# A change to a kernel

A Trainium2 kernel in raw Bass. Each change is traced through the code before it is run; then its result is given, and at the end why.

## The inputs

From the reference program:

~~~python
D_MODEL = 1024
BATCH = 1
SEQ = 512
DEPTH = 2
DEC_BATCH = 8
DEC_SEQ = 1
PAST_LEN = 4096
PAGE_SIZE = 128
N_MIX_LAYERS = (DEPTH + 1) // 2
N_CONV_LAYERS = DEPTH // 2
A_HEADS = 8
A_KV_HEADS = 2
A_GROUP = A_HEADS // A_KV_HEADS
A_HEAD_DIM = 64
WINDOW = 128
REL_BUCKETS = 32
REL_MAX_DIST = 128
B_HEADS = 4
B_DK = 64
B_DV = 128
B_CONV = 4
MLSTM_CHUNK = 64
FORGET_BIAS_LO = 3.0
FORGET_BIAS_HI = 6.0
C_WIDTH = D_MODEL
C_KERNEL = 31
N_GROUPS = 4
EXPERTS_PER_GROUP = 8
N_EXPERTS = N_GROUPS * EXPERTS_PER_GROUP
TOP_K = 2
EXPERT_FF = D_MODEL // 2
EXPERT_BLOCK = 128
EPS = 1e-6
A_Q = A_HEADS * A_HEAD_DIM
A_KV = A_KV_HEADS * A_HEAD_DIM
B_QK = B_HEADS * B_DK
B_V = B_HEADS * B_DV
MIX_WIDTH = A_Q + B_V
IN_COLS = A_Q + 2 * A_KV + 2 * B_QK + B_V + 2 * B_HEADS + B_V
SPLITS = (A_Q, A_Q + A_KV, A_Q + 2 * A_KV, A_Q + 2 * A_KV + 2 * B_QK,
          A_Q + 2 * A_KV + 2 * B_QK + B_V, A_Q + 2 * A_KV + 2 * B_QK + B_V + 2 * B_HEADS)
~~~

The reference program's inputs, by name, type and shape:

~~~text
x_prompt: float32 [1, 512, 1024]
x_sample: float32 [8, 1, 1024]
cache_win_k: float32 [1, 8, 128, 2, 64]
cache_win_v: float32 [1, 8, 128, 2, 64]
state_mlstm_c: float32 [1, 8, 4, 64, 128]
state_mlstm_n: float32 [1, 8, 4, 64]
state_mlstm_m: float32 [1, 8, 4]
state_mlstm_conv: float32 [1, 8, 3, 512]
state_conv: float32 [1, 8, 30, 1024]
norm_mix: float32 [2, 1024]
norm_ffn: float32 [2, 1024]
norm_final: float32 [1024]
rel_bias_table: float32 [32, 8]
w_in_mix: float32 [1, 1024, 2312]
b_mlstm_gates: float32 [1, 8]
w_mlstm_qk_conv: float32 [1, 4, 512]
attn_sinks: float32 [1, 8]
g_mlstm_norm: float32 [1, 512]
w_out_mix: float32 [1, 1024, 1024]
w_pw1: float32 [1, 1024, 2048]
b_pw1: float32 [1, 2048]
w_dw: float32 [1, 31, 1024]
b_dw: float32 [1, 1024]
ln_conv_g: float32 [1, 1024]
ln_conv_b: float32 [1, 1024]
w_pw2: float32 [1, 1024, 1024]
b_pw2: float32 [1, 1024]
w_router_group: float32 [2, 1024, 4]
b_router_group: float32 [2, 4]
w_router_expert: float32 [2, 4, 1024, 8]
b_router_expert: float32 [2, 4, 8]
w_expert_gate: float32 [2, 32, 1024, 512]
w_expert_up: float32 [2, 32, 1024, 512]
w_expert_down: float32 [2, 32, 512, 1024]
~~~

## The kernel

This version passes the check below. Parts that the changes do not touch are left out, as marked.

~~~python
import concourse.bass as bass
from concourse import mybir
from contextlib import ExitStack
import numpy as np
D = 1024
KT = D // 128
NP_, NS_ = 512, 8
TT = NP_ // 128
NT = TT + 1
TOK = NP_ + NS_
AH, AKV, HD, WIN = 8, 2, 64, 128
BH, DK, DV, CONV = 4, 64, 128, 4
VA = DV + 1
LCH = 128
CK = 31
NG, EG, NE, FF = 4, 8, 32, 512
# ... lines 17 to 20 left out
EPS = 1e-6
# ... lines 22 to 24 left out
NCT = 640 + 512
NCN = 136 + 512 + 512
# ... lines 27 to 58 left out
KEEP = ["ident", "before", "count", "ones", "part", "samp"]
# ... lines 60 to 66 left out
def build(nc, A, O):
# ... lines 68 to 72 left out
    with ctx:
# ... lines 74 to 98 left out
        EXP = 3 * KT * FF
        R = sb("ring", [128, 3 * EXP])
        X = sb("x", [128, NT, D])
# ... lines 102 to 105 left out
        P = ctx.enter_context(nc.psum_tensor("psum", [128, 8, 512], f32))
        SM = sb("small", [128, 256])
        def view(t, at, *dims):
            n = int(np.prod(dims))
            v = t[:, at:at + n]
            if len(dims) == 1:
                return v
            names = "abcd"[:len(dims)]
            return v.rearrange(f"p ({' '.join(names)}) -> p {' '.join(names)}",
                               **{k: d for k, d in zip(names, dims)})
# ... lines 116 to 118 left out
        ident, before, count_row, ones, part, samp = (const(n) for n in KEEP)
# ... lines 120 to 122 left out
        def rows(t):
            return NS_ if t == TT else 128
        keep_in = sem("keep_in")
        small_set = sem("small_set")
        pool_steps = sem("pool_steps")
        x_in = [sem(f"x_in{t}") for t in range(NT)]
        dve_seq, act_seq, pool_seq = sem("dve_seq"), sem("act_seq"), sem("pool_seq")
# ... lines 130 to 138 left out
        n_gain_in, n_squares, n_means, n_roots, n_h_ready, n_turned, n_copied = (
            sem(f"norm_{x}") for x in "gain_in squares means roots h_ready turned copied".split())
# ... lines 141 to 143 left out
        class Norm:
# ... lines 145 to 151 left out
            def sp(self, sp):
                sp.dma_start(self.G, self.gain.rearrange("(a d) -> a d", a=1).to_broadcast((128, D))).then_inc(n_gain_in, 16)
            def pool_store(self, pool):
                for t in range(NT):
                    pool.wait_ge(n_h_ready, self.at(t + 1, NT))
                    pool.dma_start(h_dram[t * 128:t * 128 + rows(t), :], self.HN[0:rows(t), t % 2, :]).then_inc(n_stored[t % 2], 16)
                for t in (NT - 2, NT - 1):
                    pool.wait_ge(n_stored[t % 2], self.at_store(t))
            def act(self, act, link):
# ... lines 161 to 165 left out
                nc.scalar.activation(SM[:, 16:17], part[:, 0:1], ACT.Square).then_inc(n_squares, 1)
                act.wait_ge(n_means, self.at(1, 1))
                nc.scalar.activation(SM[:, 24:24 + NT], ms, ACT.Sqrt).then_inc(n_roots, 1)
            def act_copies(self, act):
# ... lines 170 to 175 left out
                nc.scalar.activation(self.HT[:, :, NP_:TOK], P[:, 0, 0:KT * NS_].rearrange("p (k n) -> p k n", k=KT), ACT.Copy).then_inc(n_copied, 1)
            def dve(self, dve, link):
                ss, ms, rt, rr = SM[:, 0:NT], SM[:, 8:8 + NT], SM[:, 24:24 + NT], SM[:, 32:32 + NT]
                dve.wait_ge(n_squares, self.at(1, 1))
                nc.vector.tensor_scalar(ms, ss, 1.0 / D, EPS, ALU.mult, ALU.add).then_inc(n_means, 1)
# ... lines 181 to 208 left out
        WO = view(R, KT * (NCT + NCN), KT, D)
        M = {}
# ... lines 211 to 215 left out
        end = carve(R, KT * (NCT + NCN + D), qa=(4, TOK), kdup=(AKV, TOK), qkp=(4, 3 + NP_), qks=(4, NS_, CONV),
                    vaug=(NT, BH, VA), mc=(mw,), va=(NT, 136), sink=(AH,))
# ... lines 218 to 224 left out
        e1 = carve(R, 0, mix=(KT, TOK), lg=(2, 2, 256), pt=(2, 2, 128), kc=(NS_, 128), vc=(NS_, 128), scs=(NS_, 129),
                   kct=(2, 128), qb=(NS_, AH), pts=(NS_, AH))
        assert e1 <= KT * NCT, (e1, KT * NCT)
        e1b = carve(R, KT * TOK, hs=(TT, BH, DV))
        e1c = carve(R, KT * TOK, c0=(NS_, 2, VA), km=(2, 256), ew=(2, 32), hst=(32,), sq=(32,), wk=(2, 32), rc=(32,))
        assert max(e1b, e1c) <= KT * NCT
# ... lines 231 to 245 stand in the diff
        soft = [sem(f"pool_dma{i}") for i in range(SOFT)]
        lasting = [x for x in lasting if x not in soft]
        part_begins()
        by_pool = "rel_in cbuf_in sink_in wc_in sinkc_in bg_in line_stored bias_in gmr_in m0_in cv_out c0_in sm_out".split()
        E = {n: pool_sem() if n in by_pool else sem(n) for n in names}
        wi = A["w_in_mix"][0].rearrange("(k p) n -> p k n", p=128)
        def mixer_sp(sp):
            sp.dma_start(KC[:, :], A["keep"]).then_inc(keep_in, 16)
            for t in range(TT):
                sp.dma_start(X[:, t, :], A["x_prompt"][0, t * 128:(t + 1) * 128, :]).then_inc(x_in[t], 16)
            sp.dma_start(X[0:NS_, TT, :], A["x_sample"][:, 0, :]).then_inc(x_in[TT], 16)
# ... lines 257 to 264 left out
            sp.dma_start(WO, A["w_out_mix"][0].rearrange("(k p) n -> p k n", p=128)).then_inc(E["wo_in"], 16)
# ... lines 266 to 272 left out
        def mixer_pool(pool):
# ... lines 274 to 276 left out
            pool.dma_start(M["sink"], A["attn_sinks"].to_broadcast((128, AH))).then_inc(E["sink_in"], 16)
# ... lines 278 to 280 left out
            pool.dma_start(M["bg"], A["b_mlstm_gates"].to_broadcast((128, 8))).then_inc(E["bg_in"], 16)
            pool.memset(M["qkp"][:, :, 0:CONV - 1], 0.0).then_inc(E["pads_set"], 1)
            pool.wait_ge(E["line_out"], 1)
            pool.dma_start(g_dram[:, 0:128 * 385].rearrange("h (q s) -> h q s", s=385)[:, :, 0:384],
                           M["line"][0:AH, :].unsqueeze(1).to_broadcast((AH, 128, 384))).then_inc(E["line_stored"], 16)
            pool.wait_ge(E["line_stored"], 16)
            pool.memset(M["vaug"][:, :, :, DV:VA], 1.0).then_inc(E["ones_set"], 1)
# ... lines 288 to 294 left out
            pool.memset(M["qb"], 0.0).then_inc(E["qb_made"], 1)
            pool.wait_ge(E["projn_copied"], NT)
            out_dma(pool, O["p_win_v"][0, 0].rearrange("s j d -> s (j d)"), M["va"][:, TT - 1, 0:128])
            out_dma(pool, O["s_win_v"][0, :, WIN - 1].rearrange("b j d -> b (j d)"), M["va"][0:NS_, TT, 0:128])
# ... lines 299 to 304 stand in the diff
            pool.dma_start(O["p_mlstm_conv"][0, 0], M["mix"][0:3, 4, 0:512]).then_inc(E["cv_out"], 16)
            pool.dma_start(O["s_mlstm_conv"][0, :, 2, :], M["mix"][0:NS_, 5, 0:512]).then_inc(E["cv_out"], 16)
            pool.wait_ge(E["m_row"], 1)
            out_dma(pool, O["p_mlstm_m"].rearrange("a b h -> h (a b)"), M["cum"][0:BH, NP_ - 1:NP_])
            for hp in range(2):
                pool.wait_ge(E["st_new"], TT * (hp + 1))
                out_dma(pool, O["p_mlstm_c"][0, 0, 2 * hp:2 * hp + 2].rearrange("h d v -> (h d) v"), M["cst"][:, hp, 0:DV])
                out_dma(pool, O["p_mlstm_n"][0, 0, 2 * hp:2 * hp + 2].rearrange("h (d a) -> (h d) a", a=1), M["cst"][:, hp, DV:VA])
            pool.wait_ge(E["outb_turned"], TT)
            for r in range(2):
                q = slice(r * 64, r * 64 + 64)
                pool.dma_start(M["c0"][q, :, :, 0:DV].rearrange("d b p v -> d (b p) v"), A["state_mlstm_c"][0].rearrange("b (p r) d v -> r d (b p) v", r=2)[r]).then_inc(E["c0_in"], 16)
                pool.dma_start(M["c0"][q, :, :, DV:VA].rearrange("d b p v -> d (b p) v"), A["state_mlstm_n"][0].rearrange("b (p r) (d v) -> r d (b p) v", r=2, v=1)[r]).then_inc(E["c0_in"], 16)
            pool.wait_ge(E["sm_row"], 2)
            out_dma(pool, O["s_mlstm_m"][0], SM[0:NS_, 84:88])
            pool.wait_ge(E["sm_c1"], NS_)
            for r in range(2):
                q = slice(r * 64, r * 64 + 64)
                pool.dma_start(O["s_mlstm_c"][0].rearrange("b (p r) d v -> r d (b p) v", r=2)[r], M["c0"][q, :, :, 0:DV].rearrange("d b p v -> d (b p) v")).then_inc(E["sm_out"], 16)
                pool.dma_start(O["s_mlstm_n"][0].rearrange("b (p r) (d v) -> r d (b p) v", r=2, v=1)[r], M["c0"][q, :, :, DV:VA].rearrange("d b p v -> d (b p) v")).then_inc(E["sm_out"], 16)
            pool.wait_ge(E["sm_out"], 64)
            pool.wait_ge(E["cv_out"], 32)
        STEPS = [(n, p) for n in range(TT) for p in range(AH // 2)]
        GROUPS = [(t, g) for t in range(NT) for g in (0, 1)]
        def mixer_pe(pe):
# ... lines 330 to 356 left out
            def by_token(g, t, lo, hi):
                if g >= 4:
                    pe.wait_ge(E["projn_copied"], g - 3)
# ... lines 360 to 371 left out
            qa, kd, va = M["qa"], M["kdup"], M["va"]
            def score(i):
                n, p = STEPS[i]
                lo = max(n - 1, 0) * 128
# ... lines 376 to 388 left out
                        last = nc.tensor.transpose(P[:, 6, (2 * r + j) * 128:(2 * r + j + 1) * 128], M["lg"][:, i % 2, r, j * 128:(j + 1) * 128], ident)
                last.then_inc(E["pt_turned"], 1)
            def attend(i):
# ... lines 392 to 394 left out
                if i:
                    pe.wait_ge(E["att_copied"], i)
# ... lines 397 to 412 left out
            pe.wait_ge(E["qb_made"], 2)
            pe.wait_ge(E["projn_copied"], NT + len(GROUPS))
            pe.wait_ge(E["att_copied"], len(STEPS))
            for b in range(NS_):
                if b >= 2:
                    pe.wait_ge(E["sk_copied"], b - 1)
                nc.tensor.transpose(P[:, b % 2, 0:128], M["kc"][:, b, :], ident).then_inc(E["sk_turned"], 1)
# ... lines 420 to 422 left out
            pe.wait_ge(E["s_probs"], 1)
            for b in range(NS_):
                last = nc.tensor.transpose(P[:, 4, b * AH:(b + 1) * AH], M["scs"][0:AH, b, 0:128], ident[0:AH, 0:AH])
            nc.tensor.transpose(P[0:NS_, 5, 0:AH], M["scs"][0:AH, :, 128], ident[0:AH, 0:AH]).then_inc(E["s_pturned"], 1)
# ... lines 427 to 449 left out
            for t in range(TT):
                nc.tensor.transpose(P[:, 2, t * 4:t * 4 + 4], M["gg"][0:BH, t * 128:(t + 1) * 128], ident[0:BH, 0:BH])
                last = nc.tensor.transpose(P[:, 2, 16 + t * 4:20 + t * 4], M["em"][0:BH, t * 128:(t + 1) * 128], ident[0:BH, 0:BH])
            last.then_inc(E["cols_turned"], 1)
            pe.wait_ge(E["cols_copied"], 1)
            for h in range(BH):
# ... lines 456 to 462 stand in the diff
                    h, q = 2 * hp + r, slice(r * 64, r * 64 + 64)
                    for c in range(TT):
                        cs = slice(c * 128, (c + 1) * 128)
                        last = nc.tensor.matmul(P[:, 4 + h, cs], qc[q, 2 + hp, cs], qc[q, hp, cs], start=True, stop=True)
# ... lines 467 to 473 left out
                for c in range(TT):
# ... lines 475 to 484 left out
                    for r in range(2):
                        h = 2 * hp + r
                        last = nc.tensor.matmul(P[r * 64:r * 64 + 64, 4 + 2 * hp, 0:VA], M["kw"][:, c, r, :], M["vaug"][:, c, h, :], start=True, stop=True)
                    last.then_inc(E["upd_done"], 1)
            pe.wait_ge(E["outb"], 1)
            for t in range(TT):
                for h in range(BH):
# ... lines 492 to 533 stand in the diff
                pe.wait_ge(E["s_logits"], b - 1)
            nc.tensor.matmul(P[0:AH, 2 + b % 2, 0:128], M["qb"][:, b, :], M["kct"][:, b % 2, :], start=True, stop=True)
            nc.tensor.matmul(P[0:AH, 2 + b % 2, 128:129], M["qb"][:, b, :], M["kn"][:, b:b + 1], start=True, stop=True).then_inc(E["s_scored"], 1)
        def mixer_act(act):
            link = Chain(act, act_seq)
# ... lines 539 to 542 left out
            cp = lambda o, i: nc.scalar.activation(o, i, ACT.Copy)
# ... lines 544 to 563 left out
            cp(M["qks"][:, :, :, 3], s6[:, 5:9, :]).then_inc(E["projs_copied"], 1)
            for t in range(NT):
                act.wait_ge(E["projn"], t + 1)
                cp(M["va"][0:rows(t), t, :], P[0:rows(t), t % 4, 0:136]).then_inc(E["projn_copied"], 1)
            act.wait_ge(E["ones_set"], 1)
            def pt_copy(i):
# ... lines 570 to 573 left out
                cp(M["pt"][:, :, j:2, :], P[:, 6, :].rearrange("p (r j n) -> p r j n", r=2, j=2)[:, :, j:2, :]).then_inc(E["pt_copied"], 1)
            for i, (n, p) in enumerate(STEPS):
                lo = 0 if n else 128
                act.wait_ge(E["shifted"], i + 1)
                L = M["lg"][:, i % 2, :, lo:256]
                st = SM[:, 96 + 8 * (i % 2):104 + 8 * (i % 2)]
                for r in range(2):
                    nc.scalar.activation(L[:, r, :], L[:, r, :], ACT.Exp, bias=st[:, r:r + 1], accum_out=st[:, 4 + r:5 + r])
                nc.scalar.activation(st[:, 6:8], st[:, 2:4], ACT.Exp).then_inc(E["exped"], 1)
                if i:
                    pt_copy(i - 1)
                if i < len(GROUPS):
                    t, g = GROUPS[i]
                    act.wait_ge(E["projn"], NT + i + 1)
                    b, r = P[0:rows(t), (NT + i) % 4, :], rows(t)
# ... lines 589 to 600 stand in the diff
                    act.wait_ge(E["s_scored"], b - 1)
                cp(M["kct"][:, b % 2, :], P[:, b % 2, 0:128]).then_inc(E["sk_copied"], 1)
            act.wait_ge(E["s_exp"], 1)
            nc.scalar.activation(M["scs"][0:AH], M["scs"][0:AH], ACT.Exp)
            nc.scalar.activation(SM[0:AH, 128:136], SM[0:AH, 128:136], ACT.Exp).then_inc(E["s_exp"], 1)
# ... lines 606 to 609 left out
            nc.scalar.activation(M["em"][0:BH, 0:NP_], M["cum"][0:BH, 0:NP_], ACT.Exp, scale=-1.0).then_inc(E["em_made"], 1)
# ... lines 611 to 614 left out
            for h in range(BH):
                act.wait_ge(E["dw_arg"], h + 1)
                nc.scalar.activation(M["dw"][:, h % 2, :], M["dw"][:, h % 2, :], ACT.Exp, scale=-1.0).then_inc(E["dw_exp"], 1)
            act.wait_ge(E["hs_ms"], 1)
            nc.scalar.activation(SM[:, 160:176], SM[:, 160:176], ACT.Sqrt).then_inc(E["hs_rt"], 1)
            act.wait_ge(E["cv_out"], 32)
            for t in range(TT):
                act.wait_ge(E["outb_turned"], t + 1)
                cp(M["mix"][:, 4:8, t * 128:(t + 1) * 128], P[:, t, :].rearrange("p (h n) -> p h n", h=4)).then_inc(E["outb_copied"], 1)
            act.wait_ge(E["sm_row"], 1)
            link(nc.scalar.activation(SM[0:NS_, 68:72], SM[0:NS_, 68:72], ACT.Exp, scale=-1.0))
            nc.scalar.activation(SM[0:NS_, 68:72], SM[0:NS_, 68:72], ACT.Ln, bias=1.0).then_inc(E["sm_exp"], 1)
            act.wait_ge(E["sm_row"], 2)
            nc.scalar.activation(SM[0:NS_, 72:84], SM[0:NS_, 72:84], ACT.Exp).then_inc(E["sm_exp"], 1)
            act.wait_ge(E["sm_ms"], 1)
            nc.scalar.activation(M["sq"], M["sq"], ACT.Sqrt).then_inc(E["sm_ex2"], 1)
            return link.n
        def mixer_dve(dve):
            link = Chain(dve, dve_seq)
            V = nc.vector
            V.memset(SM[:, :], 0.0).then_inc(small_set, 1)
            V.memset(M["rel"][32:33, :], -BIG).then_inc(E["rel_set"], 1)
            dve.wait_ge(E["line_made"], 1)
            link(V.tensor_copy(M["line"][0:AH, :], P[0:AH, 7, 0:384]))
            V.tensor_copy(M["sbias"][0:AH, :], M["line"][0:AH, 127:256]).then_inc(E["line_out"], 1)
            norm0.dve(dve, link)
            dve.wait_ge(E["cbuf_turned"], 1)
# ... lines 642 to 648 stand in the diff
            V.tensor_tensor(va[0:NS_, TT, 128:136], va[0:NS_, TT, 128:136], M["bg"][0:NS_, :], ALU.add).then_inc(E["gates_made"], 1)
            dve.wait_ge(E["sink_in"], 16)
            dve.wait_ge(E["bias_in"], 16)
            def att_copy(i):
                n, p = STEPS[i]
                dve.wait_ge(E["att"], i + 1)
                V.tensor_copy(M["mix"][:, p, n * 128:(n + 1) * 128], P[:, 7, 0:128]).then_inc(E["att_copied"], 1)
            def conv(c):
                if c == 0:
# ... lines 658 to 660 left out
                    dve.wait_ge(E["projn"], NT + len(GROUPS))
                w, qc = M["wc"], M["qc"]
                for lo, hi, src in ((0, NP_, lambda j: M["qkp"][:, c, j:j + NP_]), (NP_, TOK, lambda j: M["qks"][:, c, :, j])):
                    link(V.tensor_scalar(qc[:, c, lo:hi], src(0), w[:, c, 0:1], None, ALU.mult))
                    for j in range(1, CONV):
                        ins = V.scalar_tensor_tensor(out=qc[:, c, lo:hi], in0=src(j), scalar=w[:, c, j:j + 1], in1=qc[:, c, lo:hi], op0=ALU.mult, op1=ALU.add)
# ... lines 667 to 680 stand in the diff
                link(V.scalar_tensor_tensor(out=L, in0=P[:, 4:6, lo:256], scalar=HD ** -0.5, in1=M["bias"][:, 2 * p:2 * p + 2, lo:256], op0=ALU.mult, op1=ALU.add))
                link(V.tensor_reduce(st[:, 0:2], L, AX, ALU.max))
# ... lines 683 to 697 stand in the diff
                for r in range(2):
                    last = V.tensor_copy(M["qb"][kv * 64:kv * 64 + 64, :, :].rearrange("p b (i r) -> p i r b", r=2)[:, 2 * kv:2 * kv + 2, r, :],
                                         qv[r * 64:r * 64 + 64, 2 * kv:2 * kv + 2, :])
            last.then_inc(E["qb_made"], 1)
            sc = M["scs"]
            for b in range(NS_):
                dve.wait_ge(E["s_scored"], b + 1)
                V.scalar_tensor_tensor(out=sc[0:AH, b, :], in0=P[0:AH, 2 + b % 2, 0:129], scalar=HD ** -0.5, in1=M["sbias"][0:AH, :],
                                       op0=ALU.mult, op1=ALU.add).then_inc(E["s_logits"], 1)
            dve.wait_ge(E["s_logits"], NS_)
# ... lines 708 to 712 left out
            V.tensor_tensor(sc[0:AH], sc[0:AH], mx.unsqueeze(2).to_broadcast((AH, NS_, 129)), ALU.subtract).then_inc(E["s_exp"], 1)
            dve.wait_ge(E["s_exp"], 2)
# ... lines 715 to 717 left out
            V.tensor_tensor(sc[0:AH], sc[0:AH], su.unsqueeze(2).to_broadcast((AH, NS_, 129)), ALU.mult).then_inc(E["s_probs"], 1)
            dve.wait_ge(E["s_pturned"], 1)
            V.tensor_copy(M["pts"], P[:, 4, 0:64].rearrange("p (b h) -> p b h", h=AH)).then_inc(E["s_pcopied"], 1)
            V.tensor_tensor(M["pm"][0:NS_], P[0:NS_, 5, 0:AH].unsqueeze(1).to_broadcast((NS_, NS_, AH)),
                            ident[0:NS_, 0:NS_].unsqueeze(2).to_broadcast((NS_, NS_, AH)), ALU.mult).then_inc(E["s_pm"], 1)
            dve.wait_ge(E["s_att"], 1)
            a6 = P[:, 6, 0:64].rearrange("p (b i r) -> p i r b", b=NS_, r=2)
            for kv in range(AKV):
# ... lines 726 to 731 stand in the diff
            V.tensor_copy(M["mix"][0:NS_, 5, 0:512], P[0:NS_, 3, :]).then_inc(E["kt_outc"], 1)
            row = lambda n: M[n][0:BH, 0:NP_]
            dve.wait_ge(E["gates_turned"], 1)
            link(V.tensor_copy(row("fg"), P[0:BH, 1, :]))
            V.scalar_tensor_tensor(out=row("ab"), in0=row("fg"), scalar=-1.0, in1=row("fg"), op0=ALU.mult, op1=ALU.max).then_inc(E["lf_abs"], 1)
# ... lines 737 to 746 left out
            for c in range(TT):
                cs, e = slice(c * 128, (c + 1) * 128), (c + 1) * 128
                link(V.tensor_tensor_scan(M["mm"][0:BH, cs], M["gg"][0:BH, cs], M["gg"][0:BH, cs], SM[0:BH, 40 + c:41 + c], ALU.max, ALU.max))
                if c < TT - 1:
# ... lines 751 to 764 stand in the diff
            qc, dw, sw, dec = M["qc"], M["dw"], M["sw"], M["dec"]
            for h in range(BH):
                q = slice(h % 2 * 64, h % 2 * 64 + 64)
                dve.wait_ge(E["bcast"], h + 1)
                V.tensor_copy(dec[q, h // 2, :], P[q, 4 + h, 127:512:128])
                V.tensor_tensor(M["qs"][:, h, :], qc[:, h // 2, 0:NP_], P[:, 4 + h, :], ALU.mult).then_inc(E["qs_made"], 1)
            dve.wait_ge(E["cols_copied"], 1)
            for hp in range(2):
# ... lines 773 to 788 left out
                for c in range(TT):
                    u = TT * hp + c
                    dve.wait_ge(E["upd_done"], u + 1)
                    C = M["cst"][:, hp, :]
# ... lines 793 to 808 left out
            hs2 = view(R, KT * NCT + 4 * TOK + TOK + TT * 128, 16, DV)
            hsf = M["hs"].rearrange("p t h v -> p (t h) v")
            link(V.tensor_tensor(hs2, hsf, hsf, ALU.mult))
            link(V.tensor_reduce(SM[:, 160:176], hs2, AX, ALU.add))
# ... lines 813 to 818 stand in the diff
                    last = V.scalar_tensor_tensor(out=M["hs"][:, c, h, :], in0=M["hs"][:, c, h, :], scalar=SM[:, 160 + j:161 + j], in1=sog[:, c, h * 128:(h + 1) * 128],
                                                  op0=ALU.mult, op1=ALU.mult)
            last.then_inc(E["outb"], 1)
            g8 = va[0:NS_, TT, 128:136]
            S8 = lambda a, b: SM[0:NS_, a:b]
# ... lines 824 to 835 left out
            for a in range(2):
                last = V.tensor_tensor(M["ew"][0:NS_, a, :].rearrange("p (b h) -> p b h", h=BH), S8(76 + 4 * a, 80 + 4 * a).unsqueeze(1).to_broadcast((NS_, NS_, BH)), eye, ALU.mult)
            last.then_inc(E["sm_w"], 1)
            dve.wait_ge(E["sm_k"], 1)
            dve.wait_ge(E["kt_outc"], 1)
            for h in range(BH):
# ... lines 842 to 849 stand in the diff
                        dve.wait_ge(E["sm_outer"], b - 1)
                    V.tensor_scalar(M["km"][0:NS_, b % 2, :], M["sg"][0:NS_, 256:512], ident[0:NS_, b:b + 1], None, ALU.mult).then_inc(E["sm_km"], 1)
                if b:
                    dve.wait_ge(E["sm_outer"], b)
                    for hp in range(2):
# ... lines 855 to 884 stand in the diff
        bf16 = mybir.dt.bfloat16
        Q = {}
        def carve_q(at, **parts):
            for n, dims in parts.items():
                Q[n] = view(AR, at, *dims)
# ... lines 890 to 918 left out
        def load_router(sp, layer):
# ... lines 920 to 923 left out
            sp.dma_start(Q["rb"][:, 0:NG], A["b_router_group"][layer:layer + 1].to_broadcast((128, NG))).then_inc(router_in, 16)
            sp.dma_start(Q["rb"][:, NG:36], A["b_router_expert"][layer:layer + 1].rearrange("a g e -> a (g e)").to_broadcast((128, NE))).then_inc(router_in, 16)
# ... lines 926 to 928 left out
        class Pass:
# ... lines 930 to 1020 left out
            def copy_y(self, eng, e, u, n, before):
                who, hf = ("y_act", 1) if eng is nc.scalar else ("y_dve", 0)
# ... lines 1023 to 1026 left out
                (nc.scalar.activation(dst, src, ACT.Copy) if hf else nc.vector.tensor_copy(dst, src)).then_inc(self.s[who], 1)
            def sigmoid(self, act, e, u, before, first=False):
# ... lines 1029 to 1031 left out
                nc.scalar.activation(Q["sg"], P[:, 2, 0:FT * CAP], ACT.Sigmoid).then_inc(self.s["sig_made"], 1)
            def hidden(self, dve, e, u, before, first=False):
                dve.wait_ge(self.s["sig_made"], self.at("sig_made", e + 1, before))
                h = Q["hid"][:, u, :]
                nc.vector.tensor_tensor(h, P[:, 2, 0:FT * CAP], Q["sg"], ALU.mult).then_inc(self.s["gs_made"], 1)
# ... lines 1037 to 1056 left out
            def move(self, pool, e, u, n, before, out):
# ... lines 1058 to 1071 left out
                else:
                    pool.indirect_dma_start(out=Q["xg"][0:CAP, u, :], out_offset=None, in_=h_dram, in_offset=off,
                                            bounds_check=TOK - 1, oob_is_err=False).then_inc(self.s[f"gathered{u}"], 16)
# ... lines 1075 to 1122 left out
        def moe_part(layer, final=False):
# ... lines 1124 to 1126 left out
            RE = {n: sem(n) for n in "logits g_arg g_exp w_arg w_exp picks ranks passes_made all_passed combined".split()}
# ... lines 1128 to 1130 left out
            if final:
                N4 = {n: sem("final_" + n) for n in "gain_in squares mean root made".split()}
            def moe_sp(sp, layer):
# ... lines 1134 to 1144 left out
                if final:
                    sp.dma_start(G_, A["norm_final"].rearrange("(a d) -> a d", a=1).to_broadcast((128, D))).then_inc(N4["gain_in"], 16)
                for t in range(NT):
                    if t >= 3:
                        sp.wait_ge(RE["combined"], t - 2)
                    for k in range(2):
                        at = k * TOK + t * 128
                        sp.dma_start((Q["yb"] if k else Q["xg"])[0:rows(t), t % 3, :], y_dram[at:at + rows(t), :]).then_inc(y_in[3 * k + t % 3], 16)
# ... lines 1153 to 1171 left out
            def moe_pe(pe, layer):
# ... lines 1173 to 1179 left out
                last.then_inc(RE["logits"], 1)
# ... lines 1181 to 1188 left out
            def moe_act(act, layer):
# ... lines 1190 to 1195 left out
                nc.scalar.activation(Q["m5"].rearrange("p a t -> p (a t)")[:, 0:4 * NT], Q["m5"].rearrange("p a t -> p (a t)")[:, 0:4 * NT], ACT.Exp).then_inc(RE["g_exp"], 1)
                act.wait_ge(RE["w_arg"], 1)
                nc.scalar.activation(Q["m5"][:, 7, :], Q["m5"][:, 7, :], ACT.Exp).then_inc(RE["w_exp"], 1)
                main_pass.middle(act, 0, main_pass.sigmoid)
                more(act, layer, lambda b: more_pass.middle(act, b, more_pass.sigmoid))
                if final:
# ... lines 1202 to 1206 left out
                    nc.scalar.activation(SM[:, 16:17], part[:, 0:1], ACT.Square).then_inc(N4["squares"], 1)
# ... lines 1208 to 1210 left out
            def moe_dve(dve, layer):
# ... lines 1212 to 1215 left out
                lg, m5, key, eq, oh1, oh2, rank = (Q[x] for x in "lg m5 key eq oh1 oh2 rank".split())
# ... lines 1217 to 1237 left out
                split = lambda v: v.rearrange("p t (g e) -> p t g e", g=NG)
# ... lines 1239 to 1334 left out
        C = {}
# ... lines 1336 to 1358 left out
        def conv_part():
# ... lines 1360 to 1372 left out
            with nc.Block() as block:
# ... lines 1374 to 1491 left out
                            last = nc.tensor.matmul(P[:, 2 + t % 2, 0:rows(t)], ones, C["sq"][:, t % 2, k, 0:rows(t)], start=(k == 0), stop=(k == CT - 1))
# ... lines 1493 to 1516 left out
                def _(act):
# ... lines 1518 to 1535 left out
                    for t in range(NT):
# ... lines 1537 to 1541 left out
                        st = C["stat"][:, t % 2, 1, 0:rows(t)]
# ... lines 1543 to 1549 left out
                def _(dve):
# ... lines 1551 to 1614 left out
                    def centre(t):
                        r, st = rows(t), C["stat"][:, t % 2]
# ... lines 1617 to 1620 left out
                    def scale(t):
                        r, st = rows(t), C["stat"][:, t % 2]
# ... lines 1623 to 1635 left out
                    def residual(g):
                        t, hf, r = g // 2, g % 2, rows(g // 2)
# ... lines 1638 to 1710 left out
~~~

## The check

Each version is built for the chip and then run in the instruction-level simulator with its race detector on. The run must end, and the outputs must be finite and agree with the reference within bounds. A version can fail by a data race, a semaphore race, a deadlock, NaN or inf, wrong values, a read of memory that it has not written, or a refusal by the build. The simulator fills memory that was never written with NaN and refuses most reads of bytes that still belong to an earlier tile.

## Change 1, to the kernel above

~~~diff
--- before.py
+++ after.py
@@ -231,15 +231,16 @@
         e2 = carve(R, KT * NCT, qc=(4, TOK), sg=(TOK,), kw=(TT, 2, 64), dw=(2, 512), sw=(2, 512), cst=(2, VA), qs=(BH, 512), gmr=(512,),
                    cols=(2, TT, BH), dec=(2, TT), wv=(4, 16))
         assert e2 <= KT * (NCT + NCN), (e2 - KT * NCT, KT * NCN)
+        M["sg4"] = view(R, KT * NCT + 4 * TOK, 4, TOK)
         carve(AR, 0, ig=(TOK,), fg=(TOK,), ab=(TOK,), lf=(TOK,), cum=(TOK,), gg=(TOK,), mm=(TOK,), em=(TOK,))
         names = """wqa_in wqk_in wva_in wg_in wv_in wog_in wo_in mc_in sink_in wc_in bg_in rel_in gmr_in cbuf_in rel_set line_made
                    line_out cv_out sinkc_in m_row line_stored bias_in cbuf_turned cbuf_copied pads_set ones_set projt projt_copied
                    projs projs_copied projn projn_copied kcache_in vcache_in scored shifted exped probs pt_turned pt_copied att
-                   att_copied conv_exp conv_in conv_q qb_made sk_turned sk_copied s_scored s_logits s_exp s_probs s_pturned
+                   att_copied conv_sig conv_in conv_q qb_made sk_turned sk_copied s_scored s_logits s_exp s_probs s_pturned
                    s_pcopied s_pm s_att gates_made gates_turned lf_abs lf_log rows_g aw_made em_made cols_turned cols_copied bcast
                    qs_made dw_arg dw_exp st_done sw_made kt_turned kw_made num_done upd_done st_new hs_ms hs_rt outb outb_turned
                    outb_copied kt_out kt_outc c0_in m0_in sm_row sm_exp sm_k sm_outer sm_c1 sm_h sm_ss sm_sqr sm_done sm_bc sm_w
-                   sm_ms sm_ex2 sm_km sm_out wout wout_added""".split()
+                   sm_ms sog_made sog_scaled sm_ex2 sm_km sm_out wout wout_added""".split()
         weight_in = {f"{n}{u}": sem(f"expert_{n}_in{u}") for n in ("gate", "up", "down") for u in range(3)}
         router_in = sem("router_in")
         act_links, dve_links = [0], [0]
@@ -299,6 +300,11 @@
             pool.wait_ge(E["projn"], NT + len(GROUPS))
             pool.dma_start(M["gmr"], A["g_mlstm_norm"].to_broadcast((128, 512))).then_inc(E["gmr_in"], 16)
             pool.dma_start(SM[0:NS_, 64:68], A["state_mlstm_m"][0]).then_inc(E["m0_in"], 16)
+            pool.wait_ge(E["gmr_in"], 16)
+            pool.wait_ge(E["sog_made"], 1)
+            for t in range(NT):
+                q = slice(0, rows(t))
+                nc.gpsimd.tensor_tensor(M["sog"][q, t, :], M["sog"][q, t, :], M["gmr"][q, :], ALU.mult).then_inc(E["sog_scaled"], 1)
             pool.wait_ge(E["kt_outc"], 1)
             out_dma(pool, O["p_win_k"][0, 0].rearrange("s j d -> s (j d)"), M["kout"])
             out_dma(pool, O["s_win_k"][0, :, WIN - 1].rearrange("b j d -> b (j d)"), M["sg"][0:NS_, 0:128])
@@ -456,7 +462,7 @@
                 nc.tensor.matmul(P[:, h, :], cat("sel")[0:BH, h * 128:(h + 1) * 128], M["mm"][0:BH, 0:NP_], start=True, stop=True)
                 nc.tensor.matmul(P[:, 4 + h, :], cat("half")[0:BH, h * 128:(h + 1) * 128], M["ab"][0:BH, 0:NP_], start=True, stop=True).then_inc(E["bcast"], 1)
             qc = M["qc"]
-            pe.wait_ge(E["conv_q"], 4)
+            pe.wait_ge(E["conv_q"], 1)
             for hp in range(2):
                 pe.wait_ge(E["qs_made"], 2 * hp + 2)
                 for r in range(2):
@@ -492,42 +498,58 @@
                     last = nc.tensor.transpose(P[:, t, h * 128:(h + 1) * 128], M["hs"][:, t, h, :], ident)
                 last.then_inc(E["outb_turned"], 1)
             pe.wait_ge(E["outb_copied"], TT)
+            pe.wait_ge(E["sog_scaled"], NT)
             for hp in range(2):
                 last = nc.tensor.transpose(P[0:NS_, 0, hp * 128:(hp + 1) * 128], qc[:, 2 + hp, NP_:TOK], ident)
             for h in range(BH):
-                last = nc.tensor.transpose(P[:, 1, h * 8:h * 8 + 8], M["sog"][0:NS_, TT, h * 128:(h + 1) * 128], ident[0:NS_, 0:NS_])
+                last = nc.tensor.transpose(P[:, 0, 256 + h * 8:264 + h * 8], M["sog"][0:NS_, TT, h * 128:(h + 1) * 128], ident[0:NS_, 0:NS_])
             last.then_inc(E["sm_k"], 1)
+            pe.wait_ge(E["wo_in"], 16)
+            def out_project(*groups):
+                for g in groups:
+                    t, hf, r = g // 2, g % 2, rows(g // 2)
+                    if g >= 4:
+                        pe.wait_ge(E["wout_added"], g - 3)
+                    for k in range(KT):
+                        last = nc.tensor.matmul(P[0:r, 4 + g % 4, :], M["mix"][:, k, t * 128:t * 128 + r], WO[:, k, hf * 512:(hf + 1) * 512], start=(k == 0), stop=(k == KT - 1))
+                    last.then_inc(E["wout"], 1)
+            def outer(*samples):
+                for b in samples:
+                    pe.wait_ge(E["sm_km"], b + 1)
+                    if b >= 2:
+                        pe.wait_ge(E["sm_c1"], b - 1)
+                    for h in range(BH):
+                        r, hp = h % 2, h // 2
+                        last = nc.tensor.matmul(P[r * 64:r * 64 + 64, 1 + b % 2, hp * VA:(hp + 1) * VA], M["km"][0:NS_, b % 2, h * 64:(h + 1) * 64],
+                                                M["vaug"][0:NS_, TT, h, :], start=True, stop=True)
+                    last.then_inc(E["sm_outer"], 1)
+            out_project(0)
             pe.wait_ge(E["sm_w"], 1)
-            nc.tensor.matmul(P[:, 2, 0:64], ones[0:NS_, :], M["ew"].rearrange("p a b -> p (a b)")[0:NS_, :], start=True, stop=True).then_inc(E["sm_bc"], 1)
-            for b in range(NS_):
-                pe.wait_ge(E["sm_km"], b + 1)
-                if b >= 2:
-                    pe.wait_ge(E["sm_c1"], b - 1)
-                for h in range(BH):
-                    r, hp = h % 2, h // 2
-                    last = nc.tensor.matmul(P[r * 64:r * 64 + 64, 4 + b % 2, hp * VA:(hp + 1) * VA], M["km"][0:NS_, b % 2, h * 64:(h + 1) * 64],
-                                            M["vaug"][0:NS_, TT, h, :], start=True, stop=True)
-                last.then_inc(E["sm_outer"], 1)
+            nc.tensor.matmul(P[:, 0, 288:352], ones[0:NS_, :], M["ew"].rearrange("p a b -> p (a b)")[0:NS_, :], start=True, stop=True).then_inc(E["sm_bc"], 1)
+            out_project(1)
+            outer(0, 1)
+            out_project(2)
+            outer(2, 3)
+            out_project(3)
+            outer(4, 5)
+            out_project(4)
+            outer(6, 7)
+            out_project(5)
             pe.wait_ge(E["sm_c1"], NS_)
             for r in range(2):
                 q = slice(r * 64, r * 64 + 64)
                 for b in range(NS_):
                     for hp in range(2):
                         j = b * BH + 2 * hp + r
-                        nc.tensor.matmul(P[:, 6 + r, j:j + 1], M["c0"][q, b, hp, 0:DV], qc[q, hp, NP_ + b:NP_ + b + 1], start=True, stop=True)
-                        last = nc.tensor.matmul(P[:, 6 + r, 64 + j:65 + j], M["c0"][q, b, hp, DV:VA].to_broadcast((64, 128)), qc[q, hp, NP_ + b:NP_ + b + 1], start=True, stop=True)
+                        nc.tensor.matmul(P[:, 1 + r, j:j + 1], M["c0"][q, b, hp, 0:DV], qc[q, hp, NP_ + b:NP_ + b + 1], start=True, stop=True)
+                        last = nc.tensor.matmul(P[:, 1 + r, 64 + j:65 + j], M["c0"][q, b, hp, DV:VA].to_broadcast((64, 128)), qc[q, hp, NP_ + b:NP_ + b + 1], start=True, stop=True)
             last.then_inc(E["sm_h"], 1)
+            out_project(6)
             pe.wait_ge(E["sm_sqr"], 1)
-            nc.tensor.matmul(P[:, 3, 0:32], ones, M["sq"], start=True, stop=True).then_inc(E["sm_ss"], 1)
-            pe.wait_ge(E["wo_in"], 16)
+            nc.tensor.matmul(P[:, 0, 352:384], ones, M["sq"], start=True, stop=True).then_inc(E["sm_ss"], 1)
+            out_project(7)
             pe.wait_ge(E["sm_done"], 1)
-            for g in range(2 * NT):
-                t, hf, r = g // 2, g % 2, rows(g // 2)
-                if g >= 4:
-                    pe.wait_ge(E["wout_added"], g - 3)
-                for k in range(KT):
-                    last = nc.tensor.matmul(P[0:r, g % 4, :], M["mix"][:, k, t * 128:t * 128 + r], WO[:, k, hf * 512:(hf + 1) * 512], start=(k == 0), stop=(k == KT - 1))
-                last.then_inc(E["wout"], 1)
+            out_project(8, 9)
         def sample_score(pe, b):
             pe.wait_ge(E["sk_copied"], b + 1)
             if b >= 2:
@@ -589,12 +611,13 @@
                     if g == 0:
                         cp(M["vaug"][0:r, t, :, 0:DV], b.rearrange("p (h v) -> p h v", h=BH)).then_inc(E["projn_copied"], 1)
                     else:
-                        nc.scalar.activation(M["sog"][0:r, t, :], b, ACT.Exp, scale=-1.0).then_inc(E["projn_copied"], 1)
-                if i in CONV_AT:
-                    c = CONV_AT.index(i)
-                    act.wait_ge(E["conv_in"], c + 1)
-                    nc.scalar.activation(M["sg"], M["qc"][:, c, :], ACT.Exp, scale=-1.0).then_inc(E["conv_exp"], 1)
+                        cp(M["sog"][0:r, t, :], b).then_inc(E["projn_copied"], 1)
             pt_copy(len(STEPS) - 1)
+            act.wait_ge(E["conv_in"], 4)
+            nc.scalar.activation(M["sg4"], M["qc"], ACT.Sigmoid).then_inc(E["conv_sig"], 1)
+            for v in (M["sog"][:, 0:TT, :], M["sog"][0:NS_, TT, :]):
+                last = nc.scalar.activation(v, v, ACT.Sigmoid)
+            last.then_inc(E["sog_made"], 1)
             for b in range(NS_):
                 act.wait_ge(E["sk_turned"], b + 1)
                 if b >= 2:
@@ -642,7 +665,7 @@
             for c in range(4):
                 last = V.tensor_copy(M["qks"][:, c, :, 0:3], P[:, 6, 128 + c * 24:152 + c * 24].rearrange("p (b j) -> p b j", j=3))
             last.then_inc(E["cbuf_copied"], 1)
-            va, sk = M["va"], M["sink"]
+            va, sk, sog = M["va"], M["sink"], M["sog"]
             dve.wait_ge(E["bg_in"], 16)
             dve.wait_ge(E["projn_copied"], NT)
             V.tensor_tensor(va[:, 0:TT, 128:136], va[:, 0:TT, 128:136], M["bg"].unsqueeze(1).to_broadcast((128, TT, 8)), ALU.add)
@@ -667,14 +690,12 @@
                         if j < CONV - 1 or hi == NP_:
                             link(ins)
                 ins.then_inc(E["conv_in"], 1)
-                dve.wait_ge(E["conv_exp"], c + 1)
-                link(V.tensor_scalar(M["sg"], M["sg"], 1.0, None, ALU.add))
-                link(V.reciprocal(M["sg"], M["sg"]))
-                V.scalar_tensor_tensor(out=qc[:, c, :], in0=qc[:, c, :], scalar=1.0 if c < 2 else DK ** -0.5, in1=M["sg"], op0=ALU.mult, op1=ALU.mult).then_inc(E["conv_q"], 1)
-            for i, (n, p) in enumerate(STEPS):
+            def step(i):
+                n, p = STEPS[i]
                 lo = 0 if n else 128
-                L = M["lg"][:, i % 2, :, lo:256]
-                st = SM[:, 96 + 8 * (i % 2):104 + 8 * (i % 2)]
+                return p, lo, M["lg"][:, i % 2, :, lo:256], SM[:, 96 + 8 * (i % 2):104 + 8 * (i % 2)]
+            def logits(i):
+                p, lo, L, st = step(i)
                 dve.wait_ge(E["scored"], i + 1)
                 if i >= 2:
                     dve.wait_ge(E["pt_turned"], i - 1)
@@ -683,15 +704,26 @@
                 link(V.tensor_tensor(st[:, 2:4], st[:, 0:2], sk[:, 2 * p:2 * p + 2], ALU.max))
                 link(V.tensor_scalar(st[:, 0:2], st[:, 2:4], -1.0, None, ALU.mult))
                 V.tensor_tensor(st[:, 2:4], sk[:, 2 * p:2 * p + 2], st[:, 0:2], ALU.add).then_inc(E["shifted"], 1)
+            logits(0)
+            for i in range(len(STEPS)):
+                ahead = i >= len(GROUPS)
+                if ahead and i + 1 < len(STEPS):
+                    logits(i + 1)
+                p, lo, L, st = step(i)
                 dve.wait_ge(E["exped"], i + 1)
                 link(V.tensor_tensor(st[:, 4:6], st[:, 4:6], st[:, 6:8], ALU.add))
                 link(V.reciprocal(st[:, 4:6], st[:, 4:6]))
                 V.tensor_tensor(L, L, st[:, 4:6].unsqueeze(2).to_broadcast((128, 2, 256 - lo)), ALU.mult).then_inc(E["probs"], 1)
                 if i:
                     att_copy(i - 1)
+                if not ahead:
+                    logits(i + 1)
                 if i in CONV_AT:
                     conv(CONV_AT.index(i))
             att_copy(len(STEPS) - 1)
+            dve.wait_ge(E["conv_sig"], 1)
+            V.tensor_tensor(M["qc"][:, 0:2, :], M["qc"][:, 0:2, :], M["sg4"][:, 0:2, :], ALU.mult)
+            V.scalar_tensor_tensor(out=M["qc"][:, 2:4, :], in0=M["qc"][:, 2:4, :], scalar=DK ** -0.5, in1=M["sg4"][:, 2:4, :], op0=ALU.mult, op1=ALU.mult).then_inc(E["conv_q"], 1)
             dve.wait_ge(E["qb_made"], 1)
             qv = M["qa"][:, :, NP_:TOK]
             for kv in range(AKV):
@@ -726,6 +758,7 @@
                 for r in range(2):
                     V.tensor_copy(M["mix"][r * 64:r * 64 + 64, 2 * kv:2 * kv + 2, NP_:TOK], a6[kv * 64:kv * 64 + 64, 2 * kv:2 * kv + 2, r, :])
             dve.wait_ge(E["kt_out"], 1)
+            dve.wait_ge(E["conv_q"], 1)
             V.tensor_copy(M["kout"], P[:, 7, 0:128])
             V.tensor_copy(M["sg"][0:NS_, 0:128], P[0:NS_, 7, 128:256])
             V.tensor_copy(M["mix"][0:3, 4, 0:512], P[0:3, 2, :])
@@ -751,14 +784,6 @@
                     link(V.tensor_tensor(SM[0:BH, 41 + c:42 + c], M["mm"][0:BH, e - 1:e], M["cum"][0:BH, e - 1:e], ALU.add))
             V.memset(SM[0:BH, 46:47], 0.0).then_inc(E["rows_g"], 1)
             V.tensor_tensor(row("cum"), row("cum"), row("mm"), ALU.add).then_inc(E["m_row"], 1)
-            dve.wait_ge(E["gmr_in"], 16)
-            sog = M["sog"]
-            link(V.tensor_scalar(sog[:, 0:TT, :], sog[:, 0:TT, :], 1.0, None, ALU.add))
-            link(V.tensor_scalar(sog[0:NS_, TT, :], sog[0:NS_, TT, :], 1.0, None, ALU.add))
-            link(V.reciprocal(sog[:, 0:TT, :], sog[:, 0:TT, :]))
-            link(V.reciprocal(sog[0:NS_, TT, :], sog[0:NS_, TT, :]))
-            V.tensor_tensor(sog[:, 0:TT, :], sog[:, 0:TT, :], M["gmr"].unsqueeze(1).to_broadcast((128, TT, 512)), ALU.mult)
-            link(V.tensor_tensor(sog[0:NS_, TT, :], sog[0:NS_, TT, :], M["gmr"][0:NS_, :], ALU.mult))
             dve.wait_ge(E["cols_turned"], 1)
             V.tensor_copy(M["cols"].rearrange("p a t h -> p (a t h)"), P[:, 2, 0:32]).then_inc(E["cols_copied"], 1)
             late = M["mc"][:, mlay["late"][0]:mlay["late"][0] + 128]
@@ -813,6 +838,7 @@
             V.tensor_scalar(SM[:, 160:176], SM[:, 160:176], 1.0 / DV, EPS, ALU.mult, ALU.add).then_inc(E["hs_ms"], 1)
             dve.wait_ge(E["hs_rt"], 1)
             link(V.reciprocal(SM[:, 160:176], SM[:, 160:176]))
+            dve.wait_ge(E["sog_scaled"], NT)
             for c in range(TT):
                 for h in range(BH):
                     j = c * BH + h
@@ -842,8 +868,12 @@
                 ins = V.tensor_scalar(M["sg"][0:NS_, 256 + h * 64:320 + h * 64], P[0:NS_, 0, h * 64:(h + 1) * 64], S8(72 + h, 73 + h), None, ALU.mult)
             link(ins)
             dve.wait_ge(E["sm_bc"], 1)
-            link(V.tensor_copy(M["wk"].rearrange("p a j -> p (a j)"), P[:, 2, 0:64]))
+            link(V.tensor_copy(M["wk"].rearrange("p a j -> p (a j)"), P[:, 0, 288:352]))
             dve.wait_ge(E["c0_in"], 64)
+            def add_out(g):
+                t, hf, r = g // 2, g % 2, rows(g // 2)
+                dve.wait_ge(E["wout"], g + 1)
+                V.tensor_tensor(X[0:r, t, hf * 512:(hf + 1) * 512], X[0:r, t, hf * 512:(hf + 1) * 512], P[0:r, 4 + g % 4, :], ALU.add).then_inc(E["wout_added"], 1)
             for b in range(NS_ + 1):
                 if b < NS_:
                     if b >= 2:
@@ -855,30 +885,33 @@
                         for r in range(2):
                             q, j = slice(r * 64, r * 64 + 64), (b - 1) * BH + 2 * hp + r
                             last = V.scalar_tensor_tensor(out=M["c0"][q, b - 1, hp, :], in0=M["c0"][q, b - 1, hp, :], scalar=M["wk"][q, 0, j:j + 1],
-                                                          in1=P[q, 4 + (b - 1) % 2, hp * VA:(hp + 1) * VA], op0=ALU.mult, op1=ALU.add)
+                                                          in1=P[q, 1 + (b - 1) % 2, hp * VA:(hp + 1) * VA], op0=ALU.mult, op1=ALU.add)
                     last.then_inc(E["sm_c1"], 1)
+                if b % 2 and b < NS_:
+                    add_out(b // 2)
+            add_out(4)
             dve.wait_ge(E["sm_h"], 1)
             par = lambda v, r: v.rearrange("p (j r) -> p r j", r=2)[:, r, :]
             for r in range(2):
-                V.tensor_tensor(par(M["rc"], r), par(P[:, 6 + r, 64:96], r), par(M["wk"][:, 1, :], r), ALU.max)
-                last = V.scalar_tensor_tensor(out=par(M["hst"], r), in0=par(P[:, 6 + r, 64:96], r), scalar=-1.0, in1=par(M["wk"][:, 1, :], r), op0=ALU.mult, op1=ALU.max)
+                V.tensor_tensor(par(M["rc"], r), par(P[:, 1 + r, 64:96], r), par(M["wk"][:, 1, :], r), ALU.max)
+                last = V.scalar_tensor_tensor(out=par(M["hst"], r), in0=par(P[:, 1 + r, 64:96], r), scalar=-1.0, in1=par(M["wk"][:, 1, :], r), op0=ALU.mult, op1=ALU.max)
             link(last)
             link(V.tensor_tensor(M["rc"], M["rc"], M["hst"], ALU.max))
             link(V.reciprocal(M["rc"], M["rc"]))
             for r in range(2):
-                last = V.tensor_tensor(par(M["hst"], r), par(P[:, 6 + r, 0:32], r), par(M["rc"], r), ALU.mult)
+                last = V.tensor_tensor(par(M["hst"], r), par(P[:, 1 + r, 0:32], r), par(M["rc"], r), ALU.mult)
             link(last)
             V.tensor_tensor(M["sq"], M["hst"], M["hst"], ALU.mult).then_inc(E["sm_sqr"], 1)
+            add_out(5)
             dve.wait_ge(E["sm_ss"], 1)
-            V.tensor_scalar(M["sq"], P[:, 3, 0:32], 1.0 / DV, EPS, ALU.mult, ALU.add).then_inc(E["sm_ms"], 1)
+            V.tensor_scalar(M["sq"], P[:, 0, 352:384], 1.0 / DV, EPS, ALU.mult, ALU.add).then_inc(E["sm_ms"], 1)
+            add_out(6)
             dve.wait_ge(E["sm_ex2"], 1)
             link(V.reciprocal(M["sq"], M["sq"]))
             link(V.tensor_tensor(M["hst"], M["hst"], M["sq"], ALU.mult))
-            V.tensor_tensor(M["mix"][:, 4:8, NP_:TOK], M["hst"].rearrange("p (b h) -> p h b", h=BH), P[:, 1, 0:32].rearrange("p (h b) -> p h b", h=BH), ALU.mult).then_inc(E["sm_done"], 1)
-            for g in range(2 * NT):
-                t, hf, r = g // 2, g % 2, rows(g // 2)
-                dve.wait_ge(E["wout"], g + 1)
-                V.tensor_tensor(X[0:r, t, hf * 512:(hf + 1) * 512], X[0:r, t, hf * 512:(hf + 1) * 512], P[0:r, g % 4, :], ALU.add).then_inc(E["wout_added"], 1)
+            V.tensor_tensor(M["mix"][:, 4:8, NP_:TOK], M["hst"].rearrange("p (b h) -> p h b", h=BH), P[:, 0, 256:288].rearrange("p (h b) -> p h b", h=BH), ALU.mult).then_inc(E["sm_done"], 1)
+            for g in range(7, 2 * NT):
+                add_out(g)
             return link.n
         CONV_AT = [11, 12, 13, 14]
         norm0 = Norm(0, A["norm_mix"][0], M["ht"], M["hn"], M["gain"], AR[:, 0:D], False, lambda e, t: e.wait_ge(x_in[t], 16))
~~~

### Trace

1. Hunks in order.
- H1: `M["sg4"]`, a (4, 520) view of R at `KT*NCT + 4*TOK`; semaphores `conv_sig`, `sog_made`, `sog_scaled`.
- H2: Pool multiplies `sog` by `gmr` per tile, increments `sog_scaled`.
- H3: PE waits `conv_q` ≥ 1 instead of 4.
- H4: PE: `sog` transposes move to `P[:,0,256:288]`, `sm_bc` to `P[:,0,288:352]`, `sm_ss` to `P[:,0,352:384]`, outer products to banks 1/2, `sm_h` to banks 1/2, output projection to banks 4..7, interleaved.
- H5: ACT copies `sog` raw; one Sigmoid into `sg4`, two on `sog`.
- H6: DVE binds `sog` early.
- H7/H8: `conv` tail removed; `logits(i)` reordered; `qc *= sg4`, `conv_q` +1.
- H9: DVE waits `conv_q` before `kout`, `sg` writes.
- H10: DVE `sog` block removed, with its `gmr_in` wait.
- H11: DVE waits `sog_scaled` ≥ 5.
- H12/H13: DVE bank reads follow H4; `add_out` interleaved.

2. `sg4` bytes. KT·NCT = 9216; `qc` is 9216..11296; `sg4` is 11296..13376. It covers `sg` (to 11816), `kw` (to 12328), `dw` (to 13352) and the head of `sw`, and ends below WO at 8·2312 = 18496. Writer: the ACT Sigmoid after `conv_in` ≥ 4, which follows DVE's `projn` ≥ 15 wait in `conv(0)`. Reader: the two DVE multiplies after `conv_sig`. The DVE writes to `sg` come behind H9's `dve.wait_ge(E["conv_q"], 1)`; later DVE writes to `dw`, `kw`, `sw` follow that wait in program order. The placement of `kout` is left out; its write also follows H9. `conv_q` sits on the second multiply; the first is the unlinked instruction before it on a FIFO engine and touches other columns. All four `qc` channels are written for 0:512 and 512:520 before `conv_in` reaches 4.

3. Attention loop, deadlock? STEPS = 16, GROUPS = 10. `logits(0)` first; i = 0..9 call `logits(i+1)` at the end (1..10); i = 10..14 call it at the start (11..15); i = 15 none. Each index once, ascending, so `shifted` counts in order. At i = 10, `logits(11)` waits `scored` ≥ 12 and `pt_turned` ≥ 10; `pt_turned` 10 needs `probs` 10, given at i = 9. Whether PE issues `score(11)` before it needs `probs` 11 is in lines left out. `logits(11)` uses `lg`/`st` slot 1, last read by step 9, whose `exped` 10 was awaited at i = 9 and whose transposes are covered by `pt_turned` ≥ 10. ACT waits `conv_in` ≥ 4 after `pt_copy(15)`; conv runs at i = 11..14, so 4 arrives; DVE's `conv_sig` wait after `att_copy(15)` is met.

4. `sog` chain. ACT copies are last issued at i = 9; the ACT waits between are on other semaphores, but `conv_in` reaches 4 only after DVE's wait for `exped` ≥ 15, which ACT compute issued after those copies raises. Pool waits `gmr_in` 16 and `sog_made` 1, SBUF operands only, legal on GpSimd; five increments give 5. Rows: 128 for t < 4, 8 for t = 4, matching what ACT wrote. DVE (H11) and PE (H4) both wait for 5. Pool's block precedes `kt_outc`, and `sog_made` does not depend on it, so no cycle.

5. Banks 4..7 for `out_project(0..3)`, which carry no `wout_added` wait. Their last DVE readers come before `outb`; PE waits `outb` earlier. `mix[:,4:8]` prompt columns are covered by `outb_copied` ≥ 4. Groups 8, 9 read sample columns after `sm_done`. Bank for g: 4,5,6,7,4,5,6,7,4,5; g = 4 waits `wout_added` ≥ 1, g = 9 waits ≥ 6.

6. Interleave for deadlock. PE: op0, bc, op1, outer 0,1, op2, outer 2,3, op3, outer 4,5, op4, outer 6,7, op5. DVE b = 1: km1, waits `sm_outer` 1, `sm_c1`=1, `add_out(0)`. b = 3: `add_out(1)`; b = 5: 2; b = 7: 3; then 4. op4 needs `wout_added` 1 (b = 1), op5 needs 2 (b = 3), op6 needs 3, op7 needs 4. `add_out(5)` after `sm_sqr`: op5 done earlier. `add_out(6)`: op6 precedes the `sm_sqr` wait. `add_out(7)` after `sm_done`: op7 precedes PE's `sm_done` wait. op8 needs 5, op9 needs 6. All are met. Banks 1/2: outer b ≥ 2 waits `sm_c1` ≥ b−1; `sm_h` writes wait `sm_c1` ≥ 8; outer 0,1 follow `outb_copied`. DVE reads bank 1 while PE writes bank 2.

7. Bank 0, `sm_bc` against the DVE reads of `P[0:NS_, 0, h*64:(h+1)*64]`. DVE order: the `ew` products, `last.then_inc(E["sm_w"], 1)`, wait `sm_k`, wait `kt_outc`, four `tensor_scalar` reads of bank 0 columns 0:256, partitions 0..7, `link(ins)`, then wait `sm_bc`. PE order: `sm_k`, `out_project(0)`, `pe.wait_ge(E["sm_w"], 1)`, matmul into `P[:, 0, 288:352]`, all 128 partitions. Is the matmul ordered after those four reads? Its only DVE-fed wait since `sm_k` is `sm_w`, incremented before the reads; `out_project(0)` has g < 4 and waits for nothing. Are the reads ordered after the matmul? DVE's `sm_bc` wait comes after them. Neither direction holds. Before the change this matmul wrote bank 2, so bank 0 had no concurrent writer. The columns are disjoint, but the Trainium skill, page "PSUM — Partial Sum Buffer", states that two engines on one bank × quadrant collide even on disjoint columns, and that guards must go by bank and quadrant. Partitions 0..7 lie in quadrant 0, which the matmul writes. An unordered TensorE write and VectorE read share bank 0, quadrant 0.

8. Other bank 0 uses. `start=True` clears bits only, so columns 0:288 keep their data. `sm_ss` writes 352:384 after `sm_sqr`, which follows the linked `wk` copy of 288:352. The read of 256:288 comes after `sm_ss` is awaited, and op8/op9 use banks 4/5. These are ordered.

9. Removed waits. `gmr_in` moved to Pool; DVE's H11 wait inherits it. `conv_exp` vanished from both engines; `conv_q` now has one increment and waiters of 1. The sigmoid replaces 1/(1+exp(−x)) with the same scale factors per channel.

10. Weighing. The sample section closes for deadlock and values. Step 3 leaves a point on unseen lines. Step 7 shows a missing order on printed lines: the `sm_bc` matmul into bank 0 against DVE's four reads of bank 0, unordered on every schedule, with both released right after `sm_w`. The forecast is a PSUM bank conflict reported as a data race; a pass follows only if the detector ignores disjoint columns of one bank.

Verdict before the run: it fails with a data race (chance of passing: 17 in 100).

### Result

The version failed with a data race.

~~~text
PsumBankConflict: PSUM bank conflict (core 0): PE WRITE(psum) and the earlier DVE READ(psum) both use PSUM bank 0, partitions 0-31, and nothing orders them: the earlier instruction is DVE instruction #379 and engine PE is only synchronized with DVE instructions through #375.
Prior Instruction I-2116 : DVE TensorScalarPtr out=[dt.float32@ring_set+11744:[[36864, 8], [1, 64]]] in=[dt.float32@psum_set+192:[[4096, 8], [1, 64]], dt.float32@small_set+75:[[256, 8], [1, 1]]] op0=AluOpType.mult reverse0=False op1=AluOpType.bypass reverse1=False apply_transpose=False is_tensor_scalar_addr=False is_scalar_tensor_tensor=False is_tensor_tensor_scan=False negate_second_output=False  update:S[dve_seq]++1
Current Instruction I-1234 :  PE Matmult wait:S[sm_w]>=1 out=[dt.float32@psum_set+288:[[4096, 128], [1, 64]]] in=[dt.float32@ring_set+6736:[[36864, 8], [1, 64]], dt.float32@keep_set+384:[[514, 8], [1, 128]]] start_tensor_calc=True stop_tensor_calc=True tile_size=(32, 128) tile_position=(0, 0)  update:S[sm_bc]++1
~~~

## Trying a fix

Step 7 found this: PE's `sm_bc` matmul (I-1234) synchronizes through DVE #375, the `sm_w` product, while #379 is the fourth bank 0 read. A repair needs separation or order; bank 3 is free after `outb_copied`, so moving the tile there adds no wait.

~~~diff
--- before.py
+++ after.py
@@ -526,5 +526,5 @@
             out_project(0)
             pe.wait_ge(E["sm_w"], 1)
-            nc.tensor.matmul(P[:, 0, 288:352], ones[0:NS_, :], M["ew"].rearrange("p a b -> p (a b)")[0:NS_, :], start=True, stop=True).then_inc(E["sm_bc"], 1)
+            nc.tensor.matmul(P[:, 3, 0:64], ones[0:NS_, :], M["ew"].rearrange("p a b -> p (a b)")[0:NS_, :], start=True, stop=True).then_inc(E["sm_bc"], 1)
             out_project(1)
             outer(0, 1)
@@ -869,5 +869,5 @@
             link(ins)
             dve.wait_ge(E["sm_bc"], 1)
-            link(V.tensor_copy(M["wk"].rearrange("p a j -> p (a j)"), P[:, 0, 288:352]))
+            link(V.tensor_copy(M["wk"].rearrange("p a j -> p (a j)"), P[:, 3, 0:64]))
             dve.wait_ge(E["c0_in"], 64)
             def add_out(g):
~~~

Bank 3 was last read by ACT's fourth `outb_copied` copy, which PE awaits, so the matmul meets no open reader; DVE's `wk` copy waits for `sm_bc`. The `sm_ss` write in bank 0 follows `sm_sqr`, hence the four reads. Banks 1, 2 and 4 to 7 have their waits, and no count changes. The risk is a later fault that the first one hid, or an unprinted use of bank 3. Chance of passing: 85 in 100.

The patched version passed the check.

The pass confirms the cause and step 8's reading that `sm_ss` may stay in bank 0; the patched version was not run on a chip. The patch cures the fault: PE no longer writes the bank that DVE is reading, no wait is added, and the interleave stays. It gives up only the packing of this tile into bank 0. Another place to mend, not run here, is `sm_w`, incremented on the last of the four reads in place of that read's `link`.

## Why change 1 failed

The rule comes from the Trainium skill, page "PSUM — Partial Sum Buffer": two engines must be ordered per bank × 32-partition quadrant, not per address. Before the change the same `sm_w` wait sufficed because the matmul wrote bank 2.

A chip would be harmed if the two overlap in time, which nothing prevents: that page reports `PSUM_COLLISION` with status 1004, and that colliding readers mostly get wrong data (not run).

The trace in hindsight. Step 7 decided it, and the forecast of a bank conflict that step 10 drew from it held. Step 8 holds too: `sm_ss` stayed in bank 0 in the patched version, which passed.

Steps 2 and 3 rested partly on left-out lines: the placement of `kout` and the order of `score(11)` on PE. Step 5 placed the last DVE readers of banks 4..7 before `outb` from partly printed loops. The patched version leaves that code alone, so in the simulator those doubts are closed. Step 10's doubt is settled as well: the detector reports disjoint columns of one bank.

To carry over. When a change moves a matmul output into spare columns of a PSUM bank that another engine reads or writes, check that it is ordered against each such access to that bank and quadrant. The matmul can wait for an increment on the access itself, on a later compute instruction of that engine or on a drain of it (an increment on a trailing nop is no completion signal), or the access can wait for the matmul. Disjoint columns do not protect.
